# Two-layer sequence mixer with product-key routed expert lookup

A Trainium2 kernel in Tile, and a series of changes to it. Each change is traced through the code, then its result is given.

`first_routes` and `mixed` are Python generators that emit the routing of the first layer and the whole mixing and routing of the second, one 128-token half at a time. `stage(l, tb, work, rate)` loops over 8 heads and 16 chosen experts: GpSimd gathers expert rows by `part["idx"]`, VectorE takes dot products, ScalarE applies Gelu, and TensorE accumulates weighted rows into two PSUM tiles `y`. Between those steps it draws `next(work, None)` at the given rate, and `run` draws until a head's key is in `self.done`. The routing arrays share the "b16" tile `route`; the residual `self.xtm` and the carried keys and values `self.kept` share the tile `stream`. The framework orders engines by tracking tile accesses in the order in which the code emits them, while `Bank.mm` marks only the first matmul of each `rows` key in a bank as starting and ties the later ones of that key to it with NoSync edges.

## The inputs

The reference program's inputs, by name, type and shape:

~~~text
x: float32 [1, 256, 1024]
c: float32 [1, 1024]
ctx: float32 [1, 256, 1024]
c_ctx: float32 [1024]
w_mod: float32 [2, 1024, 6144]
b_mod: float32 [2, 6144]
norm_mix: float32 [2, 1024]
norm_ffn: float32 [2, 1024]
w_in: float32 [2, 1024, 4352]
attn_sink: float32 [2, 8]
pool_w: float32 [2, 4, 64, 64]
pool_scale: float32 [2, 256]
w_br_attn: float32 [2, 512, 1024]
w_br_pool: float32 [2, 256, 1024]
w_br_four: float32 [2, 256, 1024]
w_out: float32 [2, 1024, 1024]
w_up: float32 [2, 1024, 5632]
conv_w: float32 [2, 3, 5632]
w_down: float32 [2, 2816, 1024]
norm_final: float32 [1024]
norm1_g_2: float32 [2, 1024]
w_in_2: float32 [2, 1024, 3212]
sb_qn_g_2: float32 [2, 64]
sb_kn_g_2: float32 [2, 64]
ml_conv_w_2: float32 [2, 4, 768]
ml_conv_b_2: float32 [2, 768]
ml_i_b_2: float32 [2, 6]
ml_f_b_2: float32 [2, 6]
sg_vn_g_2: float32 [2, 256]
sg_w_2: float32 [2, 4, 128, 128]
sg_b_2: float32 [2, 4, 128]
out_g_2: float32 [2, 1024]
w_out_2: float32 [2, 1024, 1024]
norm2_g_2: float32 [2, 1024]
peer_wq_2: float32 [2, 1024, 2048]
peer_keys_2: float32 [2, 8, 2, 128, 128]
peer_u_2: float32 [2, 16384, 1024]
peer_v_2: float32 [2, 16384, 1024]
~~~

## The kernel

This version passes the check below. Parts that the changes do not touch are left out, as marked.

~~~python
from contextlib import ExitStack
from itertools import chain
import numpy as np
import concourse.bass as bass
import concourse.tile as tile
from concourse import mybir
from concourse._compat import with_exitstack
F32 = mybir.dt.float32
F32R = mybir.dt.float32r
F16 = mybir.dt.float16
BF16 = mybir.dt.bfloat16
U32 = mybir.dt.uint32
AF = mybir.ActivationFunctionType
OP = mybir.AluOpType
AX = mybir.AxisListType
P = 128
D = 1024
KD = D // P
T = 256
DEPTH = 2
DFF = 2816
NF = DFF // P
EPS = 1e-6
NEG = -1e30
MIN32 = -3.0e38
HALVES = ((slice(0, 64), 0), (slice(64, 128), 1))
class Bank:
    def __init__(self, k, tag):
        self.k = k
        self.t = k.psum(tag)
        self.first = {}
    def mm(self, out, lhsT, rhs, rows=0):
        k = self.k
        first = self.first.get(rows)
        ins = k.nc.tensor.matmul(out, lhsT, rhs, start=first is None, stop=True, skip_group_check=True)
        if first is None:
            self.first[rows] = ins.ins.name
        else:
            k.tc.add_manual_dep(
                ins.ins, first,
                mybir.DependencyInfo(mybir.DependencyClass.NoSync, mybir.DependencyReason.DATA),
                reason="bank bits")
        return ins
class Parts:
    def __init__(self, tiles, part):
        self.tiles, self.part = tiles, part
    def __getitem__(self, i):
        p, k, c = i
        return self.tiles[k // 4][p, 2 * (k % 4) + self.part, c]
class Kernel:
    def __init__(self, tc, ctx, d, out):
# ... lines 52 to 56 left out
        self.pool = ctx.enter_context(tc.tile_pool(name="sb", bufs=1))
        self.pp = ctx.enter_context(tc.tile_pool(name="ps", bufs=1, space=bass.MemoryType.PSUM))
# ... lines 59 to 61 left out
    def name(self, s):
        self.n += 1
        return f"{s}_{self.n}"
    def psum(self, tag):
        pool = self.pp2 if tag == "sm" else self.pp
        return pool.tile([P, 512], F32, tag=tag, name=self.name(tag), bufs={"mm": 3, "sm": self.sm_bufs, "ax": 1}[tag])
    def psum_pool(self, last=False):
        if self.scope is not None:
            self.scope.__exit__(None, None, None)
        if not last:
            self.scope = self.tc.tile_pool(name=self.name("half"), bufs=1, space=bass.MemoryType.PSUM)
            self.pp2 = self.scope.__enter__()
    BUFS = {"raw": 3, "hi": 3, "lo": 3, "b16": 8, "s8": 3, "t2": 5, "t1": 2, "c1": 7, "m1": 4, "sv": 6, "ac": 1, "gq": 2, "ab": 2}
    def sb(self, shape, tag, dt=F32):
        return self.pool.tile(shape, dt, tag=tag, name=self.name(tag), bufs=self.BUFS.get(tag, 1))
    def s8(self, shape, dt=F32):
        return self.sb(shape, "s8", dt)
    def b16(self, shape, dt=F32):
        return self.sb(shape, "b16", dt)
    def t2(self, shape, dt=F32):
        return self.sb(shape, "t2", dt)
    def copy(self, out, in_, eng="act"):
        if eng == "act":
            self.nc.scalar.activation(out, in_, AF.Copy)
        else:
            self.nc.vector.tensor_copy(out, in_)
    def tt(self, out, a, b, op):
        self.nc.vector.tensor_tensor(out, a, b, op=op)
    def ts(self, out, a, s1, s2, op0, op1=None):
        if op1 is None:
            self.nc.vector.tensor_scalar(out, a, s1, None, op0=op0)
        else:
            self.nc.vector.tensor_scalar(out, a, s1, s2, op0=op0, op1=op1)
    def stt(self, out, a, s, b, op0, op1):
        self.nc.vector.scalar_tensor_tensor(out, a, s, b, op0=op0, op1=op1)
    def act(self, out, in_, fn, **kw):
        self.nc.scalar.activation(out, in_, fn, **kw)
    def split(self, x, hi, lo):
        return (self.nc.scalar.activation(hi, x, AF.Copy),
                self.nc.vector.tensor_tensor(lo, x, hi.bitcast(F32), op=OP.subtract))
    def transpose(self, out, in_):
        n = in_.shape[0]
        self.nc.tensor.transpose(out, in_, self.ident[:n, :n])
    def raw(self, ap):
        if self.raws:
            return self.raws.pop(0)
        n = ap.shape[-1]
        t = self.sb([P, 1024], "raw")
        self.nc.sync.dma_start(t[:, :n], ap)
        return t[:, :n]
# ... lines 112 to 123 left out
    def load_ahead(self, *aps):
        self.ahead = [self.unit(ap) for ap in aps]
    def mm3(self, ps, st, mv, first, last):
        (sh, sl), (mh, ml) = st, mv
        mm = self.nc.tensor.matmul
        mm(ps, sh, mh, start=first, stop=False)
        mm(ps, sh, ml, start=False, stop=False)
        mm(ps, sl, mh, start=False, stop=last)
    def fm(self, w, x, k0, nk, lo, hi, ps=None, first=True, last=True, wk0=0):
        ps = self.psum("mm") if ps is None else ps
        o = ps[:, :hi - lo]
        for k in range(nk):
            c = slice((wk0 + k) * P, (wk0 + k + 1) * P)
            self.mm3(o, (w[0][:, c], w[1][:, c]), (x[0][:, k0 + k, lo:hi], x[1][:, k0 + k, lo:hi]),
                     first and k == 0, last and k == nk - 1)
        return o
# ... lines 140 to 167 left out
    def mod_setup(self):
        self.sc = self.sb([P, KD, 2], "k_sc")
        self.act(self.sc, self.cols["cond"], AF.Silu)
        self.b_mod = self.cols["b_mod"]
        self.mods = [self.sb([P, 6, KD, 2], f"k_mod{l}") for l in range(DEPTH)]
        self.mod_pos, self.mod_end = 16, 40
    def mod_load(self, q):
        w = self.b16([P, KD, 512])
        for k in range(0, KD, 4):
            self.nc.sync.dma_start(w[:, k:k + 4], self.d["w_mod0"][q, :, k:k + 4])
        return w
# ... lines 179 to 210 left out
    def mod_add(self, acc, w, k):
        for i in range(2):
            if k == 0:
                self.ts(acc[i], w, self.sc[:, k, i:i + 1], None, OP.mult)
            else:
                self.stt(acc[i], w, self.sc[:, k, i:i + 1], acc[i], OP.mult, OP.add)
# ... lines 217 to 244 left out
    def mod_out(self, l, c, parts):
# ... lines 246 to 251 left out
        for half, part in parts.items():
# ... lines 253 to 258 left out
            if c == 2:
                self.ts(mod, mod, 0.5, None, OP.mult)
    def pow_rsqrt(self, ms, n, inv, eps=EPS):
        v = self.sb([P, 32], "c1")
        self.ts(v[:, :n], ms, inv, eps, OP.mult, OP.add)
        r = self.sb([P, 32], "c1")
        self.nc.gpsimd.tensor_tensor(r[:, :n], v[:, :n], self.mhalf[:, :n], op=OP.pow)
        return r
# ... lines 267 to 287 left out
    def across(self, r, ntb, tag="sm"):
        rb = self.psum(tag)
        for tb in range(ntb):
            self.transpose(rb[:, tb * P:(tb + 1) * P], r[:, tb:tb + 1].to_broadcast([P, P]))
        return rb
    def rms(self, x, tag="sm"):
        ntb = x[0].shape[-1] // P
        return self.across(self.pow_rsqrt(self.sums(x)[0], ntb, 1.0 / D), ntb, tag)
    def modulated(self, h, x, rb, mod_sc, mod_sh, segments, ks=range(KD)):
        for k in ks:
            for s in segments:
# ... lines 299 to 303 left out
                self.stt(h[1][:, k, c], t, sh, h[0][:, k, c].bitcast(F32), OP.add, OP.subtract)
    def normed(self, x, rb, g, xf=None):
        h = tuple(self.hx(T) for _ in range(2))
        for k in range(KD):
            t = self.t2([P, 512])[:, :T] if xf is None else xf[:, k]
            self.stt(t, x[k], g[:, k:k + 1], rb[:, :T], OP.mult, OP.mult)
            self.split(t, h[0][:, k], h[1][:, k])
        return h
    def hx(self, ntok):
        return (self.s8 if ntok == T else self.b16)([P, KD, ntok], F32R)
    def head_rms(self, sq, eps=EPS):
        bank = self.psum("sm")
        st, rb = bank[:, :T], bank[:, T:]
# ... lines 317 to 322 left out
        def spread():
            for tb in range(2):
                self.transpose(rb[:, tb * P:(tb + 1) * P], w[:, 2 * tb:2 * tb + 2].rearrange("p a b -> p (a b)"))
            return rb
# ... lines 327 to 364 left out
    def norm1(self, x, l, c, ntok, w, fill, tag="sm"):
        rb = self.rms([xk[:, :ntok] for xk in x], tag)
        self.load_ahead(*w)
        self.mod_end += fill
        self.mod_step(fill)
        if c:
            self.mod_end = DEPTH * 48
        return rb
    def layer1(self, l, x):
# ... lines 374 to 380 left out
        h = tuple(self.hx(512) for _ in range(2))
        def rope(out, src):
            raw = self.t2([P, 512])[:, :T]
            self.copy(raw, src)
# ... lines 385 to 464 left out
        def gate(i):
            ps = self.fm(self.unit(d["w_in"][l, 7 + i]), h, 0, KD, 0, n)
            self.mod_step()
            if i % 8 == 0:
                self.gt = self.b16([P, 8, n])
            g = self.gt[:, i % 8]
            self.act(g, ps, AF.Tanh, scale=0.5)
            gates.append(g)
# ... lines 473 to 651 left out
    def norm2(self, x, g, hold=0):
        rb = self.rms(x)
        self.hold = [self.chain_end] * hold
        return self.normed(x, rb, g)
    def norm2_first(self, x, g, ap, xf):
        ms = self.sums(x)[0]
        xs = self.b16([P, 2, KD, T], F32R)
        for k in range(KD):
            gk = g[:, k:k + 1]
            self.act(xs[:, 0, k], x[k], AF.Copy, scale=gk)
            self.stt(xs[:, 1, k], x[k], gk, xs[:, 0, k].bitcast(F32), OP.mult, OP.subtract)
        ps = self.fm(self.unit(ap), (xs[:, 0], xs[:, 1]), 0, KD, 0, T)
        rb = self.across(self.pow_rsqrt(ms, 2, 1.0 / D), 2)
        xn = self.normed(x, rb, g, xf)
        q = self.t2([P, 2, T])
        self.copy(q[:, 0], ps)
        self.tt(q[:, 0], q[:, 0], rb[:, :T], OP.mult)
        return xn, q
    def block2(self, x, xn):
        self.mixing(0, x, xn)
        self.experts(x)
        self.psum_pool(True)
# ... lines 674 to 684 left out
        def proj(i):
            return self.fm(self.unit(d["w_in2"][l, i]), xn, 0, KD, 0, T)
# ... lines 687 to 699 left out
            def end():
                rb = spread()
                if i == 0:
                    self.stt(t, t, gq[:, 0:1], rb, OP.mult, OP.mult)
                    return
                for h, j in HALVES:
                    self.stt(sbqk[h, 6 + 2 * m + j], t[h], gq[h, 1:2], rb[h], OP.mult, OP.mult)
# ... lines 707 to 737 left out
        def gate_if(_):
            pre_if = state["if"] = self.psum("mm")
            wif = self.unit(d["w_if"][l])
            for k in range(KD):
                c = slice(k * 38, k * 38 + 38)
                self.mm3(pre_if[0:38, :T], (wif[0][:, c], wif[1][:, c]), (xn[0][:, k], xn[1][:, k]),
                         k == 0, k == KD - 1)
        def output_gate(m):
            if m < 3:
                self.pre(og[:, m], proj(12 + m), AF.Tanh, scale=0.5)
            else:
                self.pre(og[:, m], proj(12 + m), AF.Gelu_apprx_tanh)
        def table(_):
            self.table = nc.scalar.preload_act_table_set("natural_log_exp_and_others")
            for ins in self.before:
                self.follow(self.table, ins)
        def gates(_):
            state["rows"] = self.gates_ml(l, [state["if"][r:r + 6, :T] for r in (0, 32)],
                                          cst[:, N_K2:N_K2 + 5 * T].rearrange("p (r t) -> p r t", t=T))
# ... lines 757 to 776 left out
        def finish(m):
            if m < 3:
                self.copy(yt[:, m], yp[m], "dve")
            halves[m] = self.finish_head(l, m, yt[:, m], fin[:, m], y, gate=og[:, m - 3] if 3 <= m < 6 else None)
            next(halves[m])
# ... lines 782 to 793 left out
    def pre(self, out, in_, fn, **kw):
        self.before.append(self.nc.scalar.activation(out, in_, fn, **kw))
    def exp(self, out, in_, fn=AF.Exp, **kw):
        self.follow(self.nc.scalar.activation(out, in_, fn, **kw), self.table)
    def follow(self, ins, other):
        self.tc.add_manual_dep(
            ins.ins, other.ins.name,
            mybir.DependencyInfo(mybir.DependencyClass.NoSync, mybir.DependencyReason.DATA), reason="order")
# ... lines 802 to 817 left out
    def stick(self, h, qk, v, wt, yp):
# ... lines 819 to 845 left out
        self.yb.mm(yp[m][rows, P:], v[:, 1, vc], sp[:, T:], rows=hh)
    def gates_ml(self, l, rows, rt):
        nc = self.nc
        z, a, e = (rt[0:6, i] for i in range(3))
# ... lines 850 to 873 left out
    def ml_weights(self, h, gate_rows, wt):
# ... lines 875 to 885 left out
        if h % 2:
# ... lines 887 to 890 left out
            self.exp(lb, em)
            self.act(lb, lb, AF.Square, scale=EPS ** 0.5)
    def mlstm(self, h, qk, v, t, wt, wk, state):
        nc = self.nc
        m, hh = divmod(h, 2)
        if hh == 0:
            state["out"] = Bank(self, "mm")
        out = state["out"]
        num, den = out.t[:, :T], out.t[:, T:]
        rows = slice(hh * 64, hh * 64 + 64)
        w = wt[:, 384 * h:384 * h + 384]
        s = self.psum("mm")[:, :384]
        q, k = qk[:, m], qk[:, 3 + 2 * m + hh]
        nc.tensor.matmul(s[:, :T], k[:, :P], q, start=True, stop=True)
        nc.tensor.matmul(s[:, T:], k[:, P:], q[:, P:], start=True, stop=True)
        self.stt(w, s, 0.125, w, OP.mult, OP.mult)
        vc = slice(640 + h * 64, 640 + h * 64 + 64)
        out.mm(num[rows], v[:, 0, vc], w[:, :T], rows=hh)
        out.mm(num[rows, P:], v[:, 1, vc], w[:, T:], rows=hh)
        out.mm(den[rows], self.ones[:, :64], w[:, :T], rows=hh)
        out.mm(den[rows, P:], self.ones[:, :64], w[:, T:], rows=hh)
        if hh == 0:
            return
        low = wt[:, 2304 + T * m:2304 + T * (m + 1)]
        self.act(wk[:, T:], den, AF.Square, scale=EPS ** 0.5)
        self.copy(t, num)
        self.act(wk[:, :T], t, AF.Square)
        self.tt(wk[:, T:], wk[:, T:], low, OP.max)
        self.tt(wk[:, :T], wk[:, :T], wk[:, T:], OP.add)
    def spatial(self, l, m, og, v, state, t):
        nc = self.nc
        ws = self.k2["sg_w"].rearrange("p (g t) -> p g t", g=4)
        if m == 0:
            sq = self.t2([P, 512])
            vg = v[:, :, :T]
            self.act(sq.rearrange("p (b c) -> p b c", b=2), vg, AF.Square)
            ss = self.sb([P, 32], "c1")
            nc.vector.tensor_reduce(ss[:, :8], sq.rearrange("p (g e) -> p g e", e=64), axis=AX.X, op=OP.add)
            r = self.pow_rsqrt(ss[:, :8], 8, 1.0 / 64)
            v4 = vg.rearrange("p b (g e) -> p b g e", e=64)
            self.tt(v4, v4, r[:, :8].rearrange("p (b g) -> p b g", b=2)[:, :, :, None].to_broadcast([P, 2, 4, 64]),
# ... lines 932 to 936 left out
        sel4 = self.k2["sel4"].rearrange("p (m e) -> p m e", e=P)
        bank = self.psum("sm")
        ps, pb = bank[:, :T], bank[:, T:T + P]
        for gg in range(2):
            g = 2 * m + gg
# ... lines 942 to 946 left out
        self.copy(bb, pb)
        gt = self.t2([P, 512])[:, :T]
        self.stt(gt.rearrange("p (b t) -> p b t", b=2), ps.rearrange("p (b t) -> p b t", b=2),
                 self.cols["sg_vn"][:, l, m:m + 1], bb[:, None, :].to_broadcast([P, 2, P]), OP.mult, OP.add)
        self.tt(t, og[:, 3 + m], gt, OP.mult)
    def experts(self, x):
        keep = self.b16([P, 4096])
        xf = keep[:, :2048].rearrange("p (k t) -> p k t", k=KD)
        later = keep[:, 2048:].rearrange("p (h c) -> p h c", h=8)
        xn, q = self.norm2_first(x, self.cols["norm2"][:, 0], self.d["peer_wq"][0, 0], xf)
        self.psum_pool()
        self.sm_bufs = 2
        route = self.b16([P, 2, 2048])
        self.part = {"x": route[:, :, D:]}
        c = 0
        for name, n in (("best", 16), ("pos", 16), ("si", 32), ("idx", 16), ("e", 16), ("act", 16), ("w", 16)):
            self.part[name] = route[:, :, c:c + 8 * n].rearrange("p b (h k) -> p b h k", k=n)
            c += 8 * n
        for name in ("pos", "si", "idx"):
            self.part[name] = self.part[name].bitcast(U32)
        self.done = set()
        stream = self.b16([P, 4096])
        self.xtm = stream[:, :2 * D].rearrange("p (b c) -> p b c", b=2)
        self.kept = stream[:, 2 * D:]
        first = self.first_routes(x, xf, xn, q, later)
        self.run(first, (0, 0, 1))
        self.stage(0, 0, first, 0.5)
        mix = [self.mixed(b) for b in range(2)]
        self.stage(0, 1, chain(first, mix[0]), 1.5)
        self.stage(1, 0, chain(mix[0], mix[1]), 1.6)
        self.stage(1, 1, mix[1], 1)
    def run(self, work, key):
        while key not in self.done:
            next(work)
    def stage(self, l, tb, work, rate):
        nc = self.nc
        table = self.d[f"peer_uv{l}"]
        part = {n: p[:, tb] for n, p in self.part.items()}
        y = None
        behind = []
        due = n = 0.0
        def weigh(h, k, rows):
            w = part["w"][:, h, k:k + 2]
            self.tt(w, w, part["e"][:, h, k:k + 2], OP.mult)
            dg = self.sb([P, 2, P], "lo")
            for i in range(2):
                self.act(dg[:, i], self.ident, AF.Copy, scale=w[:, i:i + 1])
            for i in range(2):
                for c in range(2):
                    nc.tensor.matmul(y[c], dg[:, i], rows[:, i, D + 512 * c:D + 512 * (c + 1)],
                                     start=h == 0 and k + i == 0, stop=h == 7 and k + i == 15)
        for h in range(8):
            self.run(work, (l, tb, h))
            for k in range(0, 16, 2):
                rows = self.b16([P, 2, 2 * D])
                for i in range(2):
                    nc.gpsimd.indirect_dma_start(
                        out=rows[:, i], out_offset=None, in_=table[:, :],
                        in_offset=bass.IndirectOffsetOnAxis(ap=part["idx"][:, h, k + i:k + i + 1], axis=0))
                for i in range(2):
                    nc.vector.scalar_tensor_tensor(
                        rows[:, i, :D], part["x"], 1.0, rows[:, i, :D], op0=OP.mult, op1=OP.mult,
                        accum_out=part["act"][:, h, k + i:k + i + 1])
                    if i == 0 and behind:
                        if y is None:
                            y = [self.pp2.tile([P, 512], F32, tag=f"y{c}", name=self.name("y"), bufs=1)
                                 for c in range(2)]
                        weigh(*behind.pop())
                self.act(part["w"][:, h, k:k + 2], part["act"][:, h, k:k + 2], AF.Gelu_apprx_tanh)
                behind.append((h, k, rows))
                due += rate
                while n + 1 <= due:
                    next(work, None)
                    n += 1
        weigh(*behind.pop())
        xt = self.xtm[:, tb]
        for c in range(2):
            cs = slice(512 * c, 512 * c + 512)
            self.tt(xt[:, cs], xt[:, cs], y[c], OP.add)
            if l + 1 == DEPTH:
                nc.sync.dma_start(self.out[0, tb * P:(tb + 1) * P, cs], xt[:, cs])
    def first_routes(self, x, xf, xn, q, later):
        nc, d = self.nc, self.d
        now = {}
        def tokens(out, src, tb):
            for k in range(0, KD, 4):
                ps = self.psum("mm")
                for i in range(4):
                    self.transpose(ps[:, i * P:(i + 1) * P], src[k + i][:, tb * P:(tb + 1) * P])
                self.copy(out[:, k * P:(k + 4) * P], ps)
        for tb in range(2):
            for h in range(8):
                if tb == 0:
                    if h:
                        q = self.t2([P, 2, T])
                    for c in range(0 if h else 1, 2):
                        self.copy(q[:, c], self.fm(self.unit(d["peer_wq"][0, 2 * h + c]), xn, 0, KD, 0, T))
                        yield
                    keys = self.raw(d["peer_keys"][0, h].rearrange("p c n -> p (c n)"))
                    ps = self.psum("mm")
                    for b in range(2):
                        for c in range(2):
                            nc.tensor.matmul(ps[:, b * T + c * P:b * T + (c + 1) * P], q[:, c, b * P:(b + 1) * P],
                                             keys[:, c * P:(c + 1) * P], start=True, stop=True)
                    s = self.t2([P, 512])
                    self.copy(s[:, :T], ps[:, :T])
                    self.copy(later[:, h], ps[:, T:])
                    src, tmp = s[:, :T], s[:, T:]
                    if h == 0:
                        tokens(self.part["x"][:, 0], [xf[:, k] for k in range(KD)], 0)
                else:
                    src, tmp = later[:, h], self.t2([P, 512])[:, :T]
                self.route(tb, h, src, tmp, self.part)
                self.done.add((0, tb, h))
                yield
                if tb == 0 and h == 3:
                    for b in range(2):
                        tokens(self.xtm[:, b], x, b)
                        yield
                if tb == 1 and h == 0:
                    tokens(self.part["x"][:, 1], [xf[:, k] for k in range(KD)], 1)
                    yield
    def t4(self):
        return self.sb([P, 1024], "hi")
    def rows_product(self, xT, units, n, per=2):
        ps = self.psum("mm")[:, :n]
        k = 0
        for ap in units:
            w = self.raw(ap)
            for i in range(per):
                self.nc.tensor.matmul(ps, xT[:, k], w[:, i * n:(i + 1) * n], start=k == 0, stop=k == KD - 1)
                k += 1
            if k < KD:
                yield
        return ps
    def token_rms(self, x):
        ss = self.sb([P, 32], "c1")
        self.act(self.t4(), x, AF.Square, accum_out=ss[:, :1])
        return self.pow_rsqrt(ss[:, :1], 1, 1.0 / D)
    def turn(self, out, x, gain=None):
        for k in range(0, KD, 4):
            ps = self.psum("mm")
            for i in range(4):
                self.transpose(ps[:, i * P:(i + 1) * P], x[:, (k + i) * P:(k + i + 1) * P])
            o = out[:, k:k + 4]
            p4 = ps.rearrange("p (k t) -> p k t", k=4)
            if gain is None:
                self.copy(o, p4)
            else:
                self.tt(o, p4, gain[:, k:k + 4, None].to_broadcast([P, 4, P]), OP.mult)
    def mixed(self, b):
        nc, d = self.nc, self.d
        l = 1
        x = self.xtm[:, b]
        if b == 0:
            cst = self.cst = self.b16([P, 4096])
            nc.sync.dma_start(cst[:, :N_K2], d["k2"][l])
            gains = d["gains"]
# ... lines 1105 to 1118 left out
        xr = self.t4()
        self.act(xr, x, AF.Copy, scale=r[:, :1])
        yield
        tile_a = self.s8([P, 2048])
        xT = tile_a[:, :D].rearrange("p (k t) -> p k t", k=KD)
        og = tile_a[:, D:D + 640]
        self.turn(xT, xr, self.cols["norm1"][:, l])
        del xr
        yield
        tile_v = self.s8([P, 2048])
        if b == 0:
            self.values = [self.kept[:, 768:768 + 774], None]
            gqk = self.gqk = self.sb([P, 2], "gq")
            self.ts(gqk[:, 0:1], self.cols["sb_g"][:, l, 0:1], 0.125, None, OP.mult)
            self.copy(gqk[:, 1:2], self.cols["sb_g"][:, l, 1:2], "dve")
        else:
            self.values[1] = tile_v[:, 768:768 + 774]
        gqk = self.gqk
        sv = [v[:, :384] for v in self.values if v is not None]
        mv = [v[:, 384:774].rearrange("p (h e) -> p h e", e=65) for v in self.values if v is not None]
        sgv = tile_v[:, 1542:1542 + T]
        ps = yield from self.rows_product(xT, [d["w_v2"][l, 0, u] for u in range(4)], 512)
        self.act(sgv, ps[:, :T], AF.Gelu_apprx_tanh)
        self.copy(sv[b][:, :T], ps[:, T:], "dve")
        yield
        ps = yield from self.rows_product(xT, [d["w_v2"][l, 1, u] for u in range(4)], 512)
        self.copy(sv[b][:, T:], ps[:, :P], "dve")
        self.copy(mv[b][:, :, :64], ps[:, P:].rearrange("p (h e) -> p h e", e=64))
# ... lines 1147 to 1149 left out
        for i in range(2):
            ps = yield from self.rows_product(xT, [d["w_c2"][i, u] for u in range(4)], 512)
            self.act(og[:, 384 + i * P:384 + (i + 1) * P], ps[:, 384:], AF.Gelu_apprx_tanh)
            self.copy(qk[:, 384 * i:384 * i + 384], ps[:, :384], "dve")
            yield
        sq = self.t4()[:, :768]
        self.act(sq, qk, AF.Square)
        ss = self.sb([P, 32], "c1")
        nc.vector.tensor_reduce(ss[:, :12], sq.rearrange("p (h e) -> p h e", e=64), axis=AX.X, op=OP.add)
        del sq
        r = self.pow_rsqrt(ss[:, :12], 12, 1.0 / 64)
        q3 = qk.rearrange("p (h e) -> p h e", e=64)
        self.tt(q3, q3, r[:, :12, None].to_broadcast([P, 12, 64]), OP.mult)
        yield
        mlt = self.t4()[:, :768]
        ps = yield from self.rows_product(xT, [d["w_c2"][2, u] for u in range(4)], 512)
        self.copy(mlt[:, :512], ps)
        yield
        ps = yield from self.rows_product(xT, [d["w_f2"][u] for u in range(4)], 422)
        self.copy(mlt[:, 512:], ps[:, :T])
        self.act(og[:, :P], ps[:, T:384], AF.Tanh, scale=0.5)
        pif = small[:, 32:70]
        self.copy(pif, ps[:, 384:422], "dve")
        yield
        ps = yield from self.rows_product(xT, [d["w_g2"][u] for u in range(2)], 256, 4)
        self.act(og[:, P:384], ps, AF.Tanh, scale=0.5)
        self.ts(og[:, :384], og[:, :384], 0.5, 0.5, OP.mult, OP.add)
        yield
        tile_q = self.s8([P, 2048])
        qT = tile_q[:, :768]
        kT = [self.kept[:, :384], tile_q[:, 768:1152]][:b + 1]
        mqT = tile_v[:, :768]
        mkT = [self.kept[:, 384:768], tile_q[:, 1152:1536]][:b + 1]
        halves = [lambda t, hh=hh: t.rearrange("p (m h t) -> p m h t", h=2, t=P)[:, :, hh] for hh in range(2)]
        for o in (qT, mqT):
            for r, hh in HALVES:
                nc.vector.memset(halves[1 - hh](o)[r], 0.0)
        for i in range(2):
            ps = self.psum("mm")[:, :384]
            for m in range(3):
                self.transpose(ps[:, m * P:(m + 1) * P], qk[:, (3 * i + m) * P:(3 * i + m + 1) * P])
            if i:
                self.act(kT[b], ps, AF.Copy, scale=gqk[:, 1:2])
            else:
                for r, hh in HALVES:
                    self.act(halves[hh](qT)[r], ps[r].rearrange("p (m t) -> p m t", t=P), AF.Copy,
                             scale=gqk[r, 0:1])
        del qk, q3
        yield
        cvt = self.t4()
        cb = cvt[:, :786].rearrange("p (m t) -> p m t", t=131)
        for i in range(2):
            ps = self.psum("mm")[:, :384]
# ... lines 1203 to 1206 left out
            self.copy(cb[:, :, :3], conv_carry, "dve")
        else:
            nc.vector.memset(cb[:, :, :3], 0.0)
            self.copy(conv_carry, cb[:, :, 128:], "dve")
        del mlt
        yield
        for i in range(2):
            o = mkT[b] if i else self.t2([P, 512])[:, :384]
            for j in range(3):
                m = 3 * i + j
                w = self.cols["ml_conv_w"][:, l, 4 * m:4 * m + 4]
                a = o[:, j * P:(j + 1) * P]
                self.ts(a, cb[:, m, 3:], w[:, 3:4], self.cols["ml_conv_b"][:, l, m:m + 1], OP.mult, OP.add)
                for s in range(1, 4):
                    self.stt(a, cb[:, m, 3 - s:131 - s], w[:, 3 - s:4 - s], a, OP.mult, OP.add)
            yield
            if i:
                self.act(o, o, AF.Silu)
            else:
                for r, hh in HALVES:
                    self.act(halves[hh](mqT)[r], o[r].rearrange("p (m t) -> p m t", t=P), AF.Silu)
            del o
        del cb, cvt
        yield
        nb = b + 1
        nh = 2 if b else 3
        n = nh * nb * P
        yb = Bank(self, "ax")
        for g in range(6 // nh):
            bank = Bank(self, "sm")
            z = bank.t[:, :n]
            z4 = z.rearrange("p (h j t) -> p h j t", h=nh, j=nb)
            for i in range(nh):
                h = g * nh + i
                m = h // 2
                for j in range(nb):
                    bank.mm(z4[:, i, j], kT[j][:, m * P:(m + 1) * P], qT[:, h * P:(h + 1) * P])
            sp = self.t2([P, 512])[:, :n]
            s4 = sp.rearrange("p (h j t) -> p h j t", h=nh, j=nb)
            self.act(sp, z, AF.Abs)
            self.act(sp, sp, AF.Exp, scale=-1.0)
            self.act(sp, sp, AF.Ln, bias=1.0)
            self.stt(sp, z, 0.0, sp, OP.max, OP.add)
            self.tt(s4[:, :, b], s4[:, :, b], k2["before"][:, None, :].to_broadcast([P, nh, P]), OP.mult)
            for i in range(nh):
                bank.mm(z4[:, i, b], self.ident16, self.lt_neg)
            bank.mm(z, k2["after"], sp)
            if b:
                for i in range(nh):
                    bank.mm(z4[:, i, 0], k2["mones"], s4[:, i, 1])
            yield
            self.act(sp, z, AF.Exp)
            for i in range(nh):
                h = g * nh + i
                for j in range(nb):
                    yb.mm(yb.t[:, h * 64:(h + 1) * 64], s4[:, i, j], sv[j][:, h * 64:(h + 1) * 64])
            yield
        y = self.t4()
        self.copy(y[:, :384], yb.t[:, :384], "dve")
        yield
        ps = self.psum("mm")
        self.transpose(ps[:38, :P], pif)
        rt = self.t2([P, 512])
        rz, ra, re, nm = (rt[0:6, i * P:(i + 1) * P] for i in range(4))
        ib, fb = (self.cols["ml_b"][0:6, l, i:i + 1] for i in range(2))
        self.act(rz, ps[32:38, :P], AF.Identity, bias=fb)
        self.act(ra, rz, AF.Abs)
        self.act(re, ra, AF.Exp, scale=-1.0)
        self.act(ra, re, AF.Ln, bias=1.0)
        self.stt(re, rz, 0.0, ra, OP.min, OP.subtract)
        one = self.ones[0:6, 0:1].to_broadcast([6, P])
        nc.vector.tensor_tensor_scan(rz, one, re, 0.0, op0=OP.mult, op1=OP.add)
        if b:
            self.ts(rz, rz, f_carry, None, OP.add)
        self.stt(ra, ps[0:6, :P], ib, rz, OP.add, OP.subtract)
        nc.vector.tensor_tensor_scan(re, one, ra, 0.0, op0=OP.mult, op1=OP.max)
        if b:
            self.ts(re, re, m_carry, None, OP.max)
        else:
            self.copy(f_carry, rz[:, P - 1:], "dve")
            self.copy(m_carry, re[:, P - 1:], "dve")
        self.ts(nm, re, -1.0, None, OP.mult)
        self.tt(re, nm, rz, OP.subtract)
        yield
# ... lines 1291 to 1296 left out
        low = ac[:, 1]
        self.act(low, ps[:, 6:12], AF.Exp, scale=2.0)
        yield
        out = Bank(self, "ax")
        for g in range(6 // nh):
            eb = Bank(self, "sm")
            e4 = eb.t[:, :n].rearrange("p (h j t) -> p h j t", h=nh, j=nb)
            w = self.t2([P, 512])[:, :n]
            w4 = w.rearrange("p (h j t) -> p h j t", h=nh, j=nb)
            sel = k2["sel6"].rearrange("p (h e) -> p h e", e=P)
            for i in range(nh):
                h = g * nh + i
                for j in range(nb):
                    eb.mm(e4[:, i, j], sel[0:6, h], nm)
                eb.mm(e4[:, i, b], self.le_neg, self.ident16)
                for j in range(nb):
                    self.act(w4[:, i, j], e4[:, i, j], AF.Exp, bias=acol[j][:, h:h + 1])
            yield
            sb = Bank(self, "sm")
            q4 = sb.t[:, :n].rearrange("p (h j t) -> p h j t", h=nh, j=nb)
            for i in range(nh):
                h = g * nh + i
                m = h // 2
                for j in range(nb):
                    sb.mm(q4[:, i, j], mkT[j][:, m * P:(m + 1) * P], mqT[:, h * P:(h + 1) * P])
            self.stt(w, sb.t[:, :n], 0.125, w, OP.mult, OP.mult)
            for i in range(nh):
                h = g * nh + i
                for j in range(nb):
                    out.mm(out.t[:, h * 65:(h + 1) * 65], w4[:, i, j], mv[j][:, h])
            yield
        o65 = out.t[:, :390].rearrange("p (h e) -> p h e", e=65)
        self.copy(y[:, 384:768].rearrange("p (h e) -> p h e", e=64), o65[:, :, :64], "dve")
        cv = self.sb([P, 32], "c1")
        nc.vector.memset(cv[:, :16], EPS)
        dn = self.sb([P, 32], "c1")
        self.act(dn[:, :6], o65[:, :, 64], AF.Square)
        self.tt(dn[:, :6], dn[:, :6], low, OP.max)
        self.ts(cv[:, 6:12], dn[:, :6], EPS, None, OP.mult)
        yield
        sq = self.t2([P, 512])[:, :T]
        self.act(sq, sgv, AF.Square)
        ss = self.sb([P, 32], "c1")
        nc.vector.tensor_reduce(ss[:, :4], sq.rearrange("p (g e) -> p g e", e=64), axis=AX.X, op=OP.add)
        r = self.pow_rsqrt(ss[:, :4], 4, 1.0 / 64)
        v3 = sgv.rearrange("p (g e) -> p g e", e=64)
        self.tt(v3, v3, r[:, :4, None].to_broadcast([P, 4, 64]), OP.mult)
        ws = k2["sg_w"].rearrange("p (g t) -> p g t", g=4)
        if b == 0:
            self.tt(ws, ws, k2["upto"][:, None, :].to_broadcast([P, 4, P]), OP.mult)
        yield
        bank = Bank(self, "sm")
        for g in range(4):
            bank.mm(bank.t[:, g * 64:(g + 1) * 64], ws[:, g], v3[:, g])
        gt = self.t2([P, 512])[:, :T]
        self.tt(gt, bank.t[:, :T], vn, OP.mult)
        for g in range(4):
            c = slice(g * 64, (g + 1) * 64)
# ... lines 1355 to 1357 left out
        sq = self.t4()
        self.act(sq, y, AF.Square)
        ss = self.sb([P, 32], "c1")
        nc.vector.tensor_reduce(ss[:, :16], sq.rearrange("p (h e) -> p h e", e=64), axis=AX.X, op=OP.add)
        del sq
        self.stt(ss[:, :16], ss[:, :16], 1.0 / 64, cv[:, :16], OP.mult, OP.add)
        r = self.sb([P, 32], "c1")
        nc.gpsimd.tensor_tensor(r[:, :16], ss[:, :16], self.mhalf[:, :16], op=OP.pow)
        y3 = y.rearrange("p (h e) -> p h e", e=64)
        self.tt(y3, y3, r[:, :16, None].to_broadcast([P, 16, 64]), OP.mult)
        self.tt(y[:, 384:768], y[:, 384:768], og[:, :384], OP.mult)
        yield
        self.turn(xT, y, self.cols["out_g"][:, l])
        del y, y3
        yield
        for g in range(2):
            ps = yield from self.rows_product(xT, [d["w_o2"][g, u] for u in range(4)], 512)
            c = slice(512 * g, 512 * g + 512)
            self.tt(x[:, c], x[:, c], ps, OP.add)
# ... lines 1377 to 1383 left out
        for g in range(4):
            ps = yield from self.rows_product(xT, [d["w_q2"][g, u] for u in range(4)], 512)
            q = self.t2([P, 512])
            self.copy(q, ps)
# ... lines 1388 to 1397 left out
                                 start=True, stop=True)
            s = self.t2([P, 512])
            self.copy(s, ps)
            yield
            for i in range(2):
                tmp = self.t2([P, 512])[:, :T]
                self.route(b, 2 * g + i, s[:, i * T:(i + 1) * T], tmp, self.part)
                self.done.add((l, b, 2 * g + i))
                yield
    def top16(self, val, idx, src, tmp):
        nc = self.nc
        nc.vector.max(val[:, :8], src)
        nc.vector.match_replace(tmp, val[:, :8], src, MIN32)
        nc.vector.max(val[:, 8:], tmp)
        nc.vector.max_index(idx[:, :8], val[:, :8], src)
        nc.vector.max_index(idx[:, 8:], val[:, 8:], tmp)
    def route(self, tb, h, src, tmp, part):
        nc = self.nc
        best, pos, si, idx, e = (part[n][:, tb, h] for n in ("best", "pos", "si", "idx", "e"))
        sv = self.sb([P, 2, 16], "sv")
        for c in range(2):
            self.top16(sv[:, c], si[:, 16 * c:16 * c + 16], src[:, c * P:(c + 1) * P], tmp[:, c * P:(c + 1) * P])
        cand = self.t2([P, 512])
        self.tt(cand[:, :T].rearrange("p (a b) -> p a b", b=16),
                sv[:, 0, :, None].to_broadcast([P, 16, 16]),
                sv[:, 1, None, :].to_broadcast([P, 16, 16]), OP.add)
        self.top16(best, pos, cand[:, :T], cand[:, T:])
        nb = self.sb([P, 1], "m1")
        self.ts(nb, best[:, 0:1], -1.0, None, OP.mult)
        s = self.sb([P, 1], "m1")
        self.act(e, best, AF.Exp, bias=nb, accum_out=s)
        r = self.sb([P, 1], "m1")
        nc.vector.reciprocal(r, s)
        self.ts(e, e, r, None, OP.mult)
        t = self.sb([P, 2, 16], "sv")
        pu = t.bitcast(U32)
        self.ts(pu[:, 0], pos, 4, None, OP.logical_shift_right)
        self.ts(pu[:, 1], pos, 15, None, OP.bitwise_and)
        wk = self.t2([P, 1024], F16)
        ab = self.sb([P, 2, 32], "ab", F16)
        self.copy(ab[:, 0], pu.rearrange("p i k -> p (i k)"), "dve")
        self.copy(ab[:, 1], si, "dve")
        p4 = ab[:, 0].rearrange("p (i k) -> p i k", i=2)
        s4 = ab[:, 1].rearrange("p (i n) -> p i n", i=2)
        iota = self.iota16[:, None, :]
        eq = wk[:, :512].rearrange("p (i k n) -> p i k n", i=2, k=16)
        for i in range(2):
            self.tt(eq[:, i], p4[:, i, :, None].to_broadcast([P, 16, 16]), iota.to_broadcast([P, 16, 16]), OP.is_equal)
            self.tt(eq[:, i], eq[:, i], s4[:, i, None, :].to_broadcast([P, 16, 16]), OP.mult)
        f = self.sb([P, 2, 16], "sv")
        nc.vector.tensor_reduce(f.rearrange("p i k -> p (i k)"), eq.rearrange("p i k n -> p (i k) n"),
                                axis=AX.X, op=OP.add)
        self.stt(idx, f[:, 0], float(P), f[:, 1], OP.mult, OP.add)
MIXING = """
q0 q2 o2 o0 q1 n1 q4 o4 q3 v0 q5 n0 n2 v1 v2 i o3 n3 n4 v3 o1 t h0 h1 c0 c3 h2 n5 s0 v4 v5 v6 v7 f0 c5 g e0 w0
w1 f6 m0 c1 m1 c4 w2 h3 h4 f3 e6 f1 w3 c2 m2 m3 h5 f4 s1 w5 w4 m4 m5 e4 f2 f7 e2 e1 e7 f5 e5 e3
"""
COLS = [("norm_mix", (DEPTH, KD)), ("norm_ffn", (DEPTH, KD)), ("norm_final", (KD,)), ("pool_scale", (DEPTH, 2)),
# ... lines 1456 to 1458 left out
N_COLS = sum(int(np.prod(s)) for _, s in COLS)
# ... lines 1460 to 1462 left out
def _feat(a):
    a = a.reshape(*a.shape[:-1], -1, P)
    return np.moveaxis(a, -1, 0)
def _blocks(w):
    L, di, do = w.shape
    return np.ascontiguousarray(w.reshape(L, di // P, P, do // P, P).transpose(0, 3, 2, 1, 4)).reshape(
        L, do // P, P, di)
def _rows(w, width):
    L, _, do = w.shape
    a = w.reshape(L, 4, 2, P, do // width, width).transpose(0, 4, 1, 3, 2, 5)
    return np.ascontiguousarray(a).reshape(L, do // width, 4, P, 2 * width)
# ... lines 1474 to 1482 left out
def _layout(i):
# ... lines 1484 to 1486 left out
    A = {}
# ... lines 1488 to 1510 left out
    cut = np.cumsum([0, 384, 384, 384, 768, 384, 384, 6, 6, 256, 256])
    part = lambda *n: np.concatenate([np.arange(cut[m], cut[m + 1]) for m in n])
    A["w_in2"] = _blocks(w[:, :, part(0, 1, 3, 5, 8)])
    A["w_v2"] = _rows(w[:, :, part(9, 2, 4)], 512)
# ... lines 1515 to 1594 left out
def body(ctx, tc, d, out):
    k = Kernel(tc, ctx, d, out)
    k.setup()
    k.block2(*k.block1())
_OUTS = [((1, T, D), 'float32')]
def kernel(**inputs):
# ... lines 1601 to 1607 left out
    for name, a in lay.items():
        a = np.ascontiguousarray(a)
        arrays[f"in_{name}_dram"] = a
        args[name] = nc.dram_tensor(f"in_{name}_dram", a.shape, _mybir.dt.from_np(a.dtype),
                                    kind="ExternalInput").ap()
    outs = [nc.dram_tensor(f"out_{i}_dram", shape, _mybir.dt.from_np(np.dtype(dtype)), kind="ExternalOutput").ap()
# ... lines 1614 to 1619 left out
~~~

## The check

Each version is built for the chip and then run in the instruction-level simulator with its race detector on. The run must end, and the outputs must be finite and agree with the reference within bounds. A version can fail by a data race (a PSUM bank conflict among them), a semaphore race, a deadlock, NaN or inf, wrong values, a read of memory that it has not written, or a refusal by the build. The simulator fills memory that was never written with NaN and refuses most reads of bytes that still belong to an earlier tile. Tile gives a tile its slot at its first write; tiles of one tag take their slots in the order in which the code first writes them, while other ready work may be reordered; a deadlock over slots is found when the kernel is built.

## Change 1, to the kernel above

~~~diff
--- before.py
+++ after.py
@@ -970,10 +970,10 @@
         self.kept = stream[:, 2 * D:]
         first = self.first_routes(x, xf, xn, q, later)
         self.run(first, (0, 0, 1))
-        self.stage(0, 0, first, 0.5)
+        self.stage(0, 0, first, 1.35)
         mix = [self.mixed(b) for b in range(2)]
-        self.stage(0, 1, chain(first, mix[0]), 1.5)
-        self.stage(1, 0, chain(mix[0], mix[1]), 1.6)
+        self.stage(0, 1, chain(first, mix[0]), 3.2)
+        self.stage(1, 0, chain(mix[0], mix[1]), 3.2)
         self.stage(1, 1, mix[1], 1)
     def run(self, work, key):
         while key not in self.done:
@@ -1237,10 +1237,10 @@
             z = bank.t[:, :n]
             z4 = z.rearrange("p (h j t) -> p h j t", h=nh, j=nb)
             for i in range(nh):
-                h = g * nh + i
-                m = h // 2
+                m, hh = divmod(g * nh + i, 2)
+                rows = HALVES[hh][0]
                 for j in range(nb):
-                    bank.mm(z4[:, i, j], kT[j][:, m * P:(m + 1) * P], qT[:, h * P:(h + 1) * P])
+                    bank.mm(z4[:, i, j], kT[j][rows, m * P:(m + 1) * P], qT[rows, m * P:(m + 1) * P])
             sp = self.t2([P, 512])[:, :n]
             s4 = sp.rearrange("p (h j t) -> p h j t", h=nh, j=nb)
             self.act(sp, z, AF.Abs)
~~~

The work rates of three `stage` calls are raised, and the `kT`/`qT` score matmuls in `mixed` contract over one 64-partition half, taking both operands at column block `m`. Two things are to be checked: whether column block `m` of `qT`, as `mixed` fills it, holds head pair `m` in both halves, and whether `mixed(b)` reads `self.xtm[:, b]` only after `stage(0, b)` has updated it.

`halves` divides the 768 columns of `qT` as "p (m h t)", so the 128-column block 2m + hh carries head 2m + hh on its own 64 partitions and the memset zeros on the others. Block m thus belongs to head m. For h = 1 the new operand reads partitions 64-127 of block 0, which are zeros; h = 3 gets head 1's queries. Only head 0 is right, a fault of values.

`mix[0]` is first drawn inside `stage(0, 1, ...)` and `mix[1]` inside `stage(1, 0, ...)`. `stage(0, b)` has emitted its add into `xt` by then, so the second place holds.

The start partitions matter too. In group 0 of `mixed(0)`, nh = 3 and nb = 1: head 0 has operands at partition 0, head 1 at 64, and both write all 128 partitions of one `Bank`. The Trainium skill's PSUM page says different row tiles cannot access one bank at the same time and leaves the synchronizing to software. `Bank.mm` adds a NoSync edge, which carries no wait. The two writes race during the run, before any output is compared.

Verdict: it fails with a data race.

Result: the version failed with a data race.

~~~text
PsumBankConflict: PSUM bank conflict (core 0): PE WRITE(sm_2704_15332) and the earlier PE WRITE(sm_2704_15332) both use PSUM bank 6, partitions 0-31, and nothing orders them: the earlier instruction is PE instruction #8122 and engine PE is only synchronized with PE instructions through #8111. PSUM collision: two Tensor Engine matmuls from different row tiles (stationary operands at SBUF partitions 0 and 64, tiling mode 64x128) write the same PSUM bank quadrant (partitions 0-127 and 0-127) without ordering. The PE array runs different row tiles of one tiling mode concurrently; on trn2 this is NRT error 1004 (PSUM_COLLISION) at 4 or more fp32 columns per matmul and silently wrong sums at 1-2 columns. Order the two with a semaphore wait, or put them on different banks. (neuron-cc's scheduler fences such pairs, in a pass concourse does not run; Tile serializes the accesses to each PSUM bank.)
[cut]
~~~

## Change 2, to the kernel above

~~~diff
--- before.py
+++ after.py
@@ -950,9 +950,7 @@
                  self.cols["sg_vn"][:, l, m:m + 1], bb[:, None, :].to_broadcast([P, 2, P]), OP.mult, OP.add)
         self.tt(t, og[:, 3 + m], gt, OP.mult)
     def experts(self, x):
-        keep = self.b16([P, 4096])
-        xf = keep[:, :2048].rearrange("p (k t) -> p k t", k=KD)
-        later = keep[:, 2048:].rearrange("p (h c) -> p h c", h=8)
+        xf = self.b16([P, KD, T])
         xn, q = self.norm2_first(x, self.cols["norm2"][:, 0], self.d["peer_wq"][0, 0], xf)
         self.psum_pool()
         self.sm_bufs = 2
@@ -968,12 +966,13 @@
         stream = self.b16([P, 4096])
         self.xtm = stream[:, :2 * D].rearrange("p (b c) -> p b c", b=2)
         self.kept = stream[:, 2 * D:]
+        later = self.kept.rearrange("p (h c) -> p h c", h=8)
         first = self.first_routes(x, xf, xn, q, later)
         self.run(first, (0, 0, 1))
-        self.stage(0, 0, first, 0.5)
+        self.stage(0, 0, first, 1.45)
         mix = [self.mixed(b) for b in range(2)]
-        self.stage(0, 1, chain(first, mix[0]), 1.5)
-        self.stage(1, 0, chain(mix[0], mix[1]), 1.6)
+        self.stage(0, 1, chain(first, mix[0]), 2.05)
+        self.stage(1, 0, chain(mix[0], mix[1]), 2.1)
         self.stage(1, 1, mix[1], 1)
     def run(self, work, key):
         while key not in self.done:
@@ -1052,19 +1051,15 @@
                     self.copy(s[:, :T], ps[:, :T])
                     self.copy(later[:, h], ps[:, T:])
                     src, tmp = s[:, :T], s[:, T:]
-                    if h == 0:
-                        tokens(self.part["x"][:, 0], [xf[:, k] for k in range(KD)], 0)
+                    if h < 2:
+                        tokens(self.part["x"][:, h], [xf[:, k] for k in range(KD)], h)
                 else:
                     src, tmp = later[:, h], self.t2([P, 512])[:, :T]
-                self.route(tb, h, src, tmp, self.part)
+                yield from self.route(tb, h, src, tmp, self.part)
                 self.done.add((0, tb, h))
                 yield
-                if tb == 0 and h == 3:
-                    for b in range(2):
-                        tokens(self.xtm[:, b], x, b)
-                        yield
-                if tb == 1 and h == 0:
-                    tokens(self.part["x"][:, 1], [xf[:, k] for k in range(KD)], 1)
+                if tb == 0 and h in (2, 3):
+                    tokens(self.xtm[:, h - 2], x, h - 2)
                     yield
     def t4(self):
         return self.sb([P, 1024], "hi")
@@ -1079,10 +1074,24 @@
             if k < KD:
                 yield
         return ps
+    def rsqrt(self, ms, n, inv=None):
+        v = self.sb([P, 32], "c1")[:, :n]
+        if inv is None:
+            v = ms
+        else:
+            self.ts(v, ms, inv, EPS, OP.mult, OP.add)
+        r = self.sb([P, 32], "c1")[:, :n]
+        self.act(r, v, AF.Ln)
+        self.act(r, r, AF.Exp, scale=-0.5)
+        t = self.sb([P, 32], "c1")[:, :n]
+        self.tt(t, r, r, OP.mult)
+        self.stt(t, t, -0.5, v, OP.mult, OP.mult)
+        self.stt(r, t, 1.5, r, OP.add, OP.mult)
+        return r
     def token_rms(self, x):
         ss = self.sb([P, 32], "c1")
         self.act(self.t4(), x, AF.Square, accum_out=ss[:, :1])
-        return self.pow_rsqrt(ss[:, :1], 1, 1.0 / D)
+        return self.rsqrt(ss[:, :1], 1, 1.0 / D)
     def turn(self, out, x, gain=None):
         for k in range(0, KD, 4):
             ps = self.psum("mm")
@@ -1157,7 +1166,7 @@
         ss = self.sb([P, 32], "c1")
         nc.vector.tensor_reduce(ss[:, :12], sq.rearrange("p (h e) -> p h e", e=64), axis=AX.X, op=OP.add)
         del sq
-        r = self.pow_rsqrt(ss[:, :12], 12, 1.0 / 64)
+        r = self.rsqrt(ss[:, :12], 12, 1.0 / 64)
         q3 = qk.rearrange("p (h e) -> p h e", e=64)
         self.tt(q3, q3, r[:, :12, None].to_broadcast([P, 12, 64]), OP.mult)
         yield
@@ -1338,7 +1347,7 @@
         self.act(sq, sgv, AF.Square)
         ss = self.sb([P, 32], "c1")
         nc.vector.tensor_reduce(ss[:, :4], sq.rearrange("p (g e) -> p g e", e=64), axis=AX.X, op=OP.add)
-        r = self.pow_rsqrt(ss[:, :4], 4, 1.0 / 64)
+        r = self.rsqrt(ss[:, :4], 4, 1.0 / 64)
         v3 = sgv.rearrange("p (g e) -> p g e", e=64)
         self.tt(v3, v3, r[:, :4, None].to_broadcast([P, 4, 64]), OP.mult)
         ws = k2["sg_w"].rearrange("p (g t) -> p g t", g=4)
@@ -1361,8 +1370,7 @@
         nc.vector.tensor_reduce(ss[:, :16], sq.rearrange("p (h e) -> p h e", e=64), axis=AX.X, op=OP.add)
         del sq
         self.stt(ss[:, :16], ss[:, :16], 1.0 / 64, cv[:, :16], OP.mult, OP.add)
-        r = self.sb([P, 32], "c1")
-        nc.gpsimd.tensor_tensor(r[:, :16], ss[:, :16], self.mhalf[:, :16], op=OP.pow)
+        r = self.rsqrt(ss[:, :16], 16)
         y3 = y.rearrange("p (h e) -> p h e", e=64)
         self.tt(y3, y3, r[:, :16, None].to_broadcast([P, 16, 64]), OP.mult)
         self.tt(y[:, 384:768], y[:, 384:768], og[:, :384], OP.mult)
@@ -1401,7 +1409,7 @@
             yield
             for i in range(2):
                 tmp = self.t2([P, 512])[:, :T]
-                self.route(b, 2 * g + i, s[:, i * T:(i + 1) * T], tmp, self.part)
+                yield from self.route(b, 2 * g + i, s[:, i * T:(i + 1) * T], tmp, self.part)
                 self.done.add((l, b, 2 * g + i))
                 yield
     def top16(self, val, idx, src, tmp):
@@ -1417,11 +1425,13 @@
         sv = self.sb([P, 2, 16], "sv")
         for c in range(2):
             self.top16(sv[:, c], si[:, 16 * c:16 * c + 16], src[:, c * P:(c + 1) * P], tmp[:, c * P:(c + 1) * P])
+            yield
         cand = self.t2([P, 512])
         self.tt(cand[:, :T].rearrange("p (a b) -> p a b", b=16),
                 sv[:, 0, :, None].to_broadcast([P, 16, 16]),
                 sv[:, 1, None, :].to_broadcast([P, 16, 16]), OP.add)
         self.top16(best, pos, cand[:, :T], cand[:, T:])
+        yield
         nb = self.sb([P, 1], "m1")
         self.ts(nb, best[:, 0:1], -1.0, None, OP.mult)
         s = self.sb([P, 1], "m1")
@@ -1444,6 +1454,7 @@
         for i in range(2):
             self.tt(eq[:, i], p4[:, i, :, None].to_broadcast([P, 16, 16]), iota.to_broadcast([P, 16, 16]), OP.is_equal)
             self.tt(eq[:, i], eq[:, i], s4[:, i, None, :].to_broadcast([P, 16, 16]), OP.mult)
+        yield
         f = self.sb([P, 2, 16], "sv")
         nc.vector.tensor_reduce(f.rearrange("p i k -> p (i k)"), eq.rearrange("p i k n -> p (i k) n"),
                                 axis=AX.X, op=OP.add)
~~~

`later` moves into `self.kept`, `route` becomes a generator, token copies and rates shift, and `mixed` takes reciprocal roots through Ln, Exp and a Newton step. Two things are to be checked: whether every read of `later` by `first_routes` precedes the writes of `mixed` into `self.kept`, and whether `rsqrt` gives the right root within the "c1" slots, also when `inv` is None.

`later` views all 2048 columns of `self.kept` as 8 x 256. `first_routes` fills `later[:, h]` while tb = 0 and reads it as `src` while tb = 1. `mixed(0)` writes `self.kept[:, :384]`, `self.kept[:, 384:768]` and `self.kept[:, 768:768 + 774]`, but its first draw comes through `chain(first, mix[0])`, once `first` is exhausted. `yield from` runs each `route` to its end before `self.done.add`, so every read of `later` is emitted earlier. Both are slices of `stream`, and the tracked accesses make the writes wait. The moved token copies are all emitted before the key (0, 0, 4), so before `stage(0, 0)` adds into `xt`. Across its yields `route` holds "t2" and "sv" tiles, and `stage` takes no tile of those tags.

`rsqrt` sets r = exp(-0.5 ln v), then t = -0.5 v r² and r = (t + 1.5) r, the Newton step for v to the power -1/2. With `inv`, v is `ms * inv + EPS`. Without it, v is `ms`, and the preceding `stt` has already scaled `ss` by 1/64 and added `cv`.

The "c1" tag has 7 slots. A call uses v, r and t beside the caller's `ss`; the tail of `mixed` adds `cv` and `dn`, so at most six of the printed ones are live at once. With `inv` None the discarded v is never written and takes no slot.

Verdict: it passes the check.

Result: the version passed the check.

## Change 3, to the kernel above

~~~diff
--- before.py
+++ after.py
@@ -970,10 +970,10 @@
         self.kept = stream[:, 2 * D:]
         first = self.first_routes(x, xf, xn, q, later)
         self.run(first, (0, 0, 1))
-        self.stage(0, 0, first, 0.5)
+        self.stage(0, 0, first, 1.35)
         mix = [self.mixed(b) for b in range(2)]
-        self.stage(0, 1, chain(first, mix[0]), 1.5)
-        self.stage(1, 0, chain(mix[0], mix[1]), 1.6)
+        self.stage(0, 1, chain(first, mix[0]), 3.2)
+        self.stage(1, 0, chain(mix[0], mix[1]), 3.2)
         self.stage(1, 1, mix[1], 1)
     def run(self, work, key):
         while key not in self.done:
@@ -1265,7 +1265,7 @@
         self.copy(y[:, :384], yb.t[:, :384], "dve")
         yield
         ps = self.psum("mm")
-        self.transpose(ps[:38, :P], pif)
+        self.transpose(ps[:38, :P], pif[:, :38])
         rt = self.t2([P, 512])
         rz, ra, re, nm = (rt[0:6, i * P:(i + 1) * P] for i in range(4))
         ib, fb = (self.cols["ml_b"][0:6, l, i:i + 1] for i in range(2))
@@ -1315,10 +1315,10 @@
             sb = Bank(self, "sm")
             q4 = sb.t[:, :n].rearrange("p (h j t) -> p h j t", h=nh, j=nb)
             for i in range(nh):
-                h = g * nh + i
-                m = h // 2
+                m, hh = divmod(g * nh + i, 2)
+                rows = HALVES[hh][0]
                 for j in range(nb):
-                    sb.mm(q4[:, i, j], mkT[j][:, m * P:(m + 1) * P], mqT[:, h * P:(h + 1) * P])
+                    sb.mm(q4[:, i, j], mkT[j][rows, m * P:(m + 1) * P], mqT[rows, m * P:(m + 1) * P])
             self.stt(w, sb.t[:, :n], 0.125, w, OP.mult, OP.mult)
             for i in range(nh):
                 h = g * nh + i
~~~

Three `stage` rates rise, `pif` gets an explicit 38-column slice, and the `mkT`/`mqT` score matmuls use one 64-partition half at column block `m`. Two things are to be checked: whether the work drawn early by `stage` leaves alone the `self.part` slices that stage still reads, and whether column block `m` of `mqT` holds head pair `m` in the partitions `rows` selects.

`route(tb, h)` writes only the slices `[:, tb, h]`. `stage(0, 0)` draws from `first`, which fills each such slice once. `stage(0, 1)` reads half 1 while `mix[0]` writes half 0; `mix[1]`, which writes half 1, starts only in `stage(1, 0)` after `mix[0]` is exhausted. The first place holds. `pif` is `small[:, 32:70]`, 38 columns already, so its slice alters nothing.

`mqT` is laid out "p (m h t)" with zeros opposite each head, so column block m belongs to head m. Head 1 reads partitions 64-127 of block 0, all zeros: a fault of values.

An earlier one stops the run. In group 0 of `mixed(0)`, `sb.mm` issues head 0 with operands at partition 0 and head 1 with operands at 64, into columns 0-127 and 128-255 of one bank, on partitions 0-127 both times. By the Trainium skill's PSUM page, different row tiles may not access one bank together, and software has to keep them apart. The NoSync edge in `Bank.mm` emits no wait, so the two writes race before outputs are compared.

Verdict: it fails with a data race.

Result: the version failed with a data race.

~~~text
PsumBankConflict: PSUM bank conflict (core 0): PE WRITE(sm_2722_15457) and the earlier PE WRITE(sm_2722_15457) both use PSUM bank 7, partitions 0-31, and nothing orders them: the earlier instruction is PE instruction #8170 and engine PE is only synchronized with PE instructions through #8158. PSUM collision: two Tensor Engine matmuls from different row tiles (stationary operands at SBUF partitions 0 and 64, tiling mode 64x128) write the same PSUM bank quadrant (partitions 0-127 and 0-127) without ordering. The PE array runs different row tiles of one tiling mode concurrently; on trn2 this is NRT error 1004 (PSUM_COLLISION) at 4 or more fp32 columns per matmul and silently wrong sums at 1-2 columns. Order the two with a semaphore wait, or put them on different banks. (neuron-cc's scheduler fences such pairs, in a pass concourse does not run; Tile serializes the accesses to each PSUM bank.)
[cut]
~~~

## Change 4, to the kernel above

~~~diff
--- before.py
+++ after.py
@@ -970,10 +970,10 @@
         self.kept = stream[:, 2 * D:]
         first = self.first_routes(x, xf, xn, q, later)
         self.run(first, (0, 0, 1))
-        self.stage(0, 0, first, 0.5)
+        self.stage(0, 0, first, 1.35)
         mix = [self.mixed(b) for b in range(2)]
-        self.stage(0, 1, chain(first, mix[0]), 1.5)
-        self.stage(1, 0, chain(mix[0], mix[1]), 1.6)
+        self.stage(0, 1, chain(first, mix[0]), 3.2)
+        self.stage(1, 0, chain(mix[0], mix[1]), 3.2)
         self.stage(1, 1, mix[1], 1)
     def run(self, work, key):
         while key not in self.done:
~~~

The rates at which the first three `stage` calls draw background work are raised to 1.35, 3.2 and 3.2, and nothing else is altered. Two things are to be checked: whether `mixed(b)` reads `self.xtm[:, b]` only after `stage(0, b)` has added `y` to it, and whether the work drawn earlier leaves untouched the `self.part` slices that the running `stage` still reads.

`first` has 34 yields, and 5 are drawn by `self.run(first, (0, 0, 1))`. `stage(0, 0, first, 1.35)` draws up to 86 more, so both `tokens(self.xtm[:, b], x, b)` copies are emitted within it, and its last lines add `y` into `xtm[:, 0]`. The `mixed` generators are created after that call returns. `mixed(0)` begins in `stage(0, 1)`. The 204 draws there cannot reach `mixed(1)`, because `chain(first, mix[0])` ends with `mix[0]` and `next(work, None)` then does nothing. `mixed(1)` begins in `stage(1, 0)`, after `stage(0, 1)` has added into `xtm[:, 1]`. The tracked accesses order each read after its add.

`route(tb, h)` writes the slices `[:, tb, h]`. In layer 0 each is filled once, before its key is added. `stage(0, 1)` reads half 1 while `mixed(0)` writes half 0. `stage(1, 0)` reads half 0; `mixed(1)` starts once `mixed(0)` has filled all eight heads, and writes half 1. `part["x"][:, 1]` is ready because `first` is exhausted in `stage(0, 0)`. A higher rate moves work earlier but never across these borders.

Verdict: it passes the check.

Result: the version passed the check.
